# A change to a kernel

A Trainium2 kernel in raw Bass. Each change is traced through the code before it is run; then its result is given, and at the end why.

## The inputs

From the reference program:

~~~python
D_MODEL = 1024
BATCH = 1
SEQ = 256
DEPTH = 2
DEC_BATCH = 1
DEC_SEQ = 64
PAST_LEN = 128
CHUNK = 64
PLE_DIM = 256
D_FF = 2816
EPS = 1e-6
GLA_HEADS = 4
GLA_DK = D_MODEL // 2 // GLA_HEADS
GLA_DV = D_MODEL // GLA_HEADS
GLA_RANK = 16
GLA_TAU = 16.0
SWA_HEADS = 16
SWA_KV_HEADS = 4
SWA_GROUP = SWA_HEADS // SWA_KV_HEADS
SWA_HD = D_MODEL // SWA_HEADS
WINDOW = 128
WIN_CHUNKS = WINDOW // CHUNK
SPLITS = (D_MODEL, D_MODEL,
          GLA_HEADS * GLA_DK, GLA_HEADS * GLA_DK, GLA_HEADS * GLA_DV, GLA_HEADS * GLA_DV, GLA_RANK,
          SWA_HEADS * SWA_HD, SWA_KV_HEADS * SWA_HD, SWA_KV_HEADS * SWA_HD)
D_IN = sum(SPLITS)
kernel_name = 'hybrid_gla_swa_sink_macaron_stream_step'
_drawn_inputs = setup_inputs
def setup_inputs(seed: int = 0) -> dict:
    key = jax.random.key(seed)
    ks = jax.random.split(key, 32)
    nrm = jax.random.normal
    D = D_MODEL
    win = min(WINDOW, PAST_LEN)
    def gain(k, width):
        return 1.0 + 0.02 * nrm(k, (DEPTH, width), jnp.float32)
    return {
        'x_prompt': nrm(ks[0], (BATCH, SEQ, D), jnp.float32),
        'x_sample': nrm(ks[1], (DEC_BATCH, DEC_SEQ, D), jnp.float32),
        'p_prompt': nrm(ks[2], (DEPTH, BATCH, SEQ, PLE_DIM), jnp.float32),
        'p_sample': nrm(ks[3], (DEPTH, DEC_BATCH, DEC_SEQ, PLE_DIM), jnp.float32),
        'cache_swa_k': nrm(ks[4], (DEPTH, DEC_BATCH, win, SWA_KV_HEADS, SWA_HD), jnp.float32),
        'cache_swa_v': nrm(ks[5], (DEPTH, DEC_BATCH, win, SWA_KV_HEADS, SWA_HD), jnp.float32),
        'state_gla': 0.5 * nrm(ks[6], (DEPTH, DEC_BATCH, GLA_HEADS, GLA_DK, GLA_DV), jnp.float32),
        'g_ffn1': gain(ks[7], D),
        'w_ffn1_up': nrm(ks[8], (DEPTH, D, 2 * D_FF), jnp.float32) * D ** -0.5,
        'w_ffn1_down': nrm(ks[9], (DEPTH, D_FF, D), jnp.float32) * D_FF ** -0.5,
        'g_mix': gain(ks[10], D),
        'w_in': nrm(ks[11], (DEPTH, D, D_IN), jnp.float32) * D ** -0.5,
        'w_gla_a2': nrm(ks[12], (DEPTH, GLA_RANK, GLA_HEADS * GLA_DK), jnp.float32) * GLA_RANK ** -0.5,
        'b_gla_a': 0.01 * nrm(ks[13], (DEPTH, GLA_HEADS * GLA_DK), jnp.float32),
        'g_gla': gain(ks[14], GLA_HEADS * GLA_DV),
        'swa_sinks': 0.5 * nrm(ks[15], (DEPTH, SWA_HEADS), jnp.float32),
        'w_out': nrm(ks[16], (DEPTH, D, D), jnp.float32) * D ** -0.5,
        'g_ffn2': gain(ks[17], D),
        'w_ffn2_up': nrm(ks[18], (DEPTH, D, 2 * D_FF), jnp.float32) * D ** -0.5,
        'w_ffn2_down': nrm(ks[19], (DEPTH, D_FF, D), jnp.float32) * D_FF ** -0.5,
        'g_ple': gain(ks[20], D),
        'w_ple_gate': nrm(ks[21], (DEPTH, D, D), jnp.float32) * D ** -0.5,
        'w_ple': nrm(ks[22], (DEPTH, PLE_DIM, D), jnp.float32) * PLE_DIM ** -0.5,
        'g_final': 1.0 + 0.02 * nrm(ks[23], (D,), jnp.float32),
    }
def setup_inputs(seed=0):
    import zlib
    import numpy as np
    out = dict(_drawn_inputs(seed))
    spreads = {}
    factors = {'g_ffn1': 4.087,
     'b_gla_a': 8.0,
     'g_gla': 29.828,
     'swa_sinks': 64.0,
     'g_ffn2': 5.87,
     'g_ple': 64.0,
     'g_final': 8.417}
    for name, (base, spread) in spreads.items():
        noise = np.random.default_rng([zlib.crc32(name.encode()), seed]).standard_normal(out[name].shape)
        drawn = base * np.exp(spread * noise) if base else spread * noise
        out[name] = __import__('jax').numpy.asarray(drawn.astype(out[name].dtype))
    for name, factor in factors.items():
        out[name] = (out[name] * factor).astype(out[name].dtype)
    return out
~~~

## The kernel

This version passes the check below. Parts that the changes do not touch are left out, as marked.

~~~python
from contextlib import ExitStack
import concourse.bass as bass
from concourse import mybir
P = 128
D = 1024
DEPTH = 2
DFF = 2816
T_PROMPT, T_SAMPLE = 256, 64
T = T_PROMPT + T_SAMPLE
KD_ = D // P
FF = DFF // P
COLS = 256
EPS = 1e-6
HEADS, DK, DV, RANK, TAU = 4, 128, 256, 16, 16.0
KVH, HD, CACHE = 4, 64, 128
PLE = 256
C_GA, C_GB, C_QA, C_KA, C_VA, C_RA, C_LR, C_QB, C_KB, C_VB = (
    0, 1024, 2048, 2560, 3072, 4096, 5120, 5136, 6160, 6416)
MIX = ([("rank", C_LR)] + [("ka", C_KA + COLS * i) for i in range(2)] + [("qa", C_QA + COLS * i) for i in range(2)]
       + [("va", C_VA + COLS * i) for i in range(4)] + [("kb", C_KB), ("vb", C_VB)]
       + [("qb", C_QB + COLS * i) for i in range(4)] + [("ga", C_GA + COLS * i) for i in range(4)]
       + [("ra", C_RA + COLS * i) for i in range(4)] + [("gb", C_GB + COLS * i) for i in range(4)])
KIND = [k for k, _ in MIX]
FIRST = {k: KIND.index(k) for k in set(KIND)}
PAIRS = FF // 2
PARTS = [(0, 6), (6, 6), (12, 5), (17, 5)]
U1 = 0
D1 = U1 + 2 * PAIRS
W_MIX = D1 + 4 * len(PARTS)
W_OUT = W_MIX + len(MIX)
U2 = W_OUT + 4
D2 = U2 + 2 * PAIRS
W_PLE = D2 + 4 * len(PARTS)
W_PG = W_PLE + 1
UNITS = W_PG + 4
RAW_SLOTS, SPLIT_SLOTS = 4, 2
assert UNITS % RAW_SLOTS == 0 and UNITS % SPLIT_SLOTS == 0
def kept_by(w):
    return sum(k not in ("rank", "kb", "ra") for k in KIND[:w + 1])
HALVES = [64, 32, 16, 8, 4, 2, 1]
N_CONSTS = 8 + 3 + 2 * (2 * len(HALVES) - 1)
G_FFN1, G_MIX, G_FFN2, G_PLE, G_GLA, B_DECAY, VECS = 0, 8, 16, 24, 32, 40, 44
class Event:
    def __init__(self, sem, per_layer, start=0):
        self.sem, self.per_layer, self.start = sem, per_layer, start
    def __call__(self, layer, n):
        return self.sem, layer * self.per_layer + (n + self.start)
def trunk_kernel(nc, xT, peT, kcT, vc, s0, vecs, g_final, sinks,
# ... lines 49 to 51 left out
    ALU, ACT, AX = mybir.AluOpType, mybir.ActivationFunctionType, mybir.AxisListType
# ... lines 53 to 61 left out
    with ctx:
        def sb(name, shape, dt=fp32):
            return ctx.enter_context(nc.sbuf_tensor(name, shape, dt))
# ... lines 65 to 69 left out
        u_lo = sb("u_lo", [P, KD_ * T + 64], f32r)
        sq_acc = sb("sq_acc", [P, 2, T])
        sq = sb("sq", [P, 2, T])
        root = sb("root", [P, T])
        scale = sb("scale", [P, T])
        wide = sb("wide", [P, 2, T])
        ones = sb("ones", [P, P])
        ident = sb("ident", [P, P])
# ... lines 78 to 81 left out
        gfin = sb("gfin", [P, KD_])
        nsink = sb("nsink", [P, DEPTH * 16])
        eps = sb("eps", [P, 1])
        row_max = sb("row_max_t", [P, 2, 3])
        shift = sb("shift_t", [P, 2, 3])
        sink_d = sb("sink_d", [P, 2, 3])
        sums = sb("sums_t", [P, 2, 3])
        den = sb("den_t", [P, 2, 3])
        last_decay = sb("last_decay", [P, HEADS, 2])
        with ExitStack() as ffn:
            def fb(name, shape, dt=fp32):
                return ffn.enter_context(nc.sbuf_tensor(name, shape, dt))
            h_hi = fb("h_hi", [P, FF, T], f32r)
            h_lo = fb("h_lo", [P, FF, T], f32r)
            gate = fb("gate", [P, 2, T])
            h_wide = fb("h_wide", [P, 2, T])
            pe_raw = fb("pe_raw", [P, 2, T])
            pe_hi = fb("pe_hi", [P, 2, T], f32r)
            pe_lo = fb("pe_lo", [P, 2, T], f32r)
            ple = fb("ple", [P, KD_, T])
        mix = ExitStack()
        with mix:
            def mb(name, shape, dt=fp32):
                return mix.enter_context(nc.sbuf_tensor(name, shape, dt))
            qk = mb("qk", [P, 2 * HEADS * T + 64])
            bo = mb("bo", [P, KD_ * T])
            span = mb("span", [P, HEADS * T])
            wk = mb("wk", [P, HEADS * T + 64 + 3 * 512])
            vg = mb("vg", [P, 3 * HEADS * DV])
            s_prompt = mb("s_prompt", [P, HEADS, DV])
            s_sample = mb("s_sample", [P, HEADS, DV])
            qs = mb("qs", [P, KD_, T])
            kd = mb("kd", [P, KVH, T + CACHE])
            vs = mb("vs", [P, 3, KVH * HD])
            vs_shift = mb("vs_shift", [P, 2, KVH * HD])
            vcache = mb("vcache", [P, KVH * HD])
        q_gla = qk[:, 0:HEADS * T].rearrange("p (h t) -> p h t", h=HEADS)
        k_gla = qk[:, HEADS * T:2 * HEADS * T].rearrange("p (h t) -> p h t", h=HEADS)
        k_flat = qk[:, HEADS * T:2 * HEADS * T + 64]
        gate_a = qk[:, 0:KD_ * T].rearrange("p (c t) -> p c t", c=KD_)
        cum = bo[:, 0:HEADS * T].rearrange("p (h t) -> p h t", h=HEADS)
        o_gla = bo[:, :].rearrange("p (c t) -> p c t", c=KD_)
        span_h = span[:, :].rearrange("p (h t) -> p h t", h=HEADS)
        pair_flat = wk[:, 0:HEADS * T + 64]
        pair = wk[:, 0:HEADS * T].rearrange("p (h t) -> p h t", h=HEADS)
        k_rows = wk[:, HEADS * T + 64:].rearrange("p (t c) -> p t c", t=3)
        rank = wk[0:RANK, HEADS * T + 64:HEADS * T + 64 + T]
        wa2 = wk[0:RANK, HEADS * T + 64 + T:HEADS * T + 64 + T + HEADS * DK]
        probs = wk[:, 0:1024].rearrange("p (e c) -> p e c", e=2)
        probs_t = wk[:, 1024:2048].rearrange("p (e c) -> p e c", e=2)
        v_gla = vg[:, :].rearrange("p (t c) -> p t c", t=3)
        gate_b = vg[:, 0:KD_ * T].rearrange("p (c t) -> p c t", c=KD_)
        sets = [ctx.enter_context(nc.psum_tensor(f"set{i}", [P, 2, 512], fp32)) for i in range(2)]
        aux = ctx.enter_context(nc.psum_tensor("aux", [P, 4, 512], fp32))
        def ev(name, per_layer, start=0):
            return Event(ctx.enter_context(nc.semaphore(name)), per_layer, start)
        raw_loaded = [ev(f"raw_loaded{i}", 16 * UNITS // RAW_SLOTS) for i in range(RAW_SLOTS)]
        high_done = ev("high_done", UNITS)
        split_done = ev("split_done", UNITS, RAW_SLOTS)
        products_done = ev("products_done", UNITS, SPLIT_SLOTS)
        x_ready = ev("x_ready", 16, 2)
        sq_ready = ev("sq_ready", 16, 4)
        acc_ready = ev("acc_ready", 8, 2)
        norm_sum = ev("norm_sum", 4)
        norm_root = ev("norm_root", 4)
        norm_scale = ev("norm_scale", 4)
        u_wide = ev("u_wide", 40)
        u_high = ev("u_high", 40)
        u_ready = ev("u_ready", 40)
        silu_done = ev("silu_done", 2 * PAIRS)
        h_full = ev("h_full", 2 * PAIRS)
        h_high = ev("h_high", 2 * PAIRS)
        h_ready = ev("h_ready", 2 * PAIRS)
        pe_loaded = ev("pe_loaded", 16)
        pe_high = ev("pe_high", 1)
        pe_ready = ev("pe_ready", 1)
        ple_done = ev("ple_done", 3)
        ple_kept = ev("ple_kept", 4)
        pg_gate = ev("pg_gate", 4)
        pg_prod = ev("pg_prod", 4)
        mix_loaded = ev("mix_loaded", 16 * 5)
        stored = ev("stored", 16 * 8)
        mix_kept = ev("mix_kept", kept_by(len(MIX) - 1))
        kb_kept = ev("kb_kept", 4)
        ra_read = ev("ra_read", 4)
        ra_gate = ev("ra_gate", 4)
        ra_tanh = ev("ra_tanh", 4)
        oa_gated = ev("oa_gated", 4)
        ob_gated = ev("ob_gated", 4)
        rank_kept = ev("rank_kept", 1)
        pads_cleared = ev("pads_cleared", 2)
        v_half = ev("v_half", 5)
        logits = ev("logits", 1)
        logit_full = ev("logit_full", HEADS)
        logit_floor = ev("logit_floor", 1)
        logit_abs = ev("logit_abs", 1)
        logit_exp = ev("logit_exp", 1)
        logit_log = ev("logit_log", 1)
        cum_done = ev("cum_done", 3 * HEADS)
        diag_done = ev("diag_done", 1)
        diag_kept = ev("diag_kept", 1)
        span_done = ev("span_done", 2 * len(HALVES))
        span_exp = ev("span_exp", len(HALVES))
        pair_done = ev("pair_done", 2 * len(HALVES))
        level_done = ev("level_done", len(HALVES))
        level_kept = ev("level_kept", 2 * len(HALVES))
        carry_exp = ev("carry_exp", 1)
        q_carried = ev("q_carried", 1)
        key_span = ev("key_span", 2)
        key_exp = ev("key_exp", 1)
        k_carried = ev("k_carried", 1)
        last_exp = ev("last_exp", 1)
        keys_turned = ev("keys_turned", 1)
        keys_kept = ev("keys_kept", 1)
        keys_tail = ev("keys_tail", 1)
        state_sum = ev("state_sum", 3)
        state_first = ev("state_first", 1)
        state_new = ev("state_new", 2 * HEADS)
        gla_out = ev("gla_out", 2)
        gla_kept = ev("gla_kept", 2)
        gla_sq = ev("gla_sq", 2)
        gla_sum = ev("gla_sum", 2)
        gla_root = ev("gla_root", 2)
        gla_scale = ev("gla_scale", 2)
        gla_norm = ev("gla_norm", 8)
        v_shifted = ev("v_shifted", 3)
        p_zeroed = ev("p_zeroed", 1)
        scores_done = ev("scores_done", 8)
        max_done = ev("max_done", 32)
        shift_done = ev("shift_done", 8)
        sink_diff = ev("sink_diff", 8)
        probs_done = ev("probs_done", 64)
        sink_exp = ev("sink_exp", 8)
        den_done = ev("den_done", 8)
        recip_done = ev("recip_done", 8)
        scaled = ev("scaled", 24)
        turned = ev("turned", 8)
        turned_kept = ev("turned_kept", 16)
        turned_odd = ev("turned_odd", 16)
        heads_out = ev("heads_out", 8)
        heads_kept = ev("heads_kept", 8)
        consts = ev("consts", 0)
        loaded = ev("loaded", 0)
# ... lines 225 to 232 left out
        def _(sp):
            def load(layer, v, src, n_k, cols, extra=0, ahead=None):
                slot = v % RAW_SLOTS
                sp.wait_ge(*split_done(layer, v + extra - (RAW_SLOTS - 1)))
                if ahead is not None:
                    ahead(layer)
                dst = raw[slot][:, 0:n_k * cols].rearrange("p (k c) -> p k c", k=n_k)
                sp.dma_start(dst, src).then_inc(raw_loaded[slot].sem, 16)
            def load_up(layer, first, w):
                with sp.Fori(0, PAIRS // 2) as i:
                    for j in range(4):
                        c0 = DFF * (j % 2) + COLS * (j // 2)
                        load(layer, first + j, w[layer, :, :, bass.ds(i * (2 * COLS) + c0, COLS)], KD_, COLS, i * 4)
                for j in range(2):
                    c0 = DFF * j + COLS * (PAIRS - 1)
                    load(layer, first + 2 * (PAIRS - 1) + j, w[layer, :, :, c0:c0 + COLS], KD_, COLS)
            def load_down(layer, first, w):
                with sp.Fori(0, 4) as g:
                    for j, (k0, n) in enumerate(PARTS):
                        load(layer, first + j, w[layer, :, k0:k0 + n, bass.ds(g * COLS, COLS)], n, COLS, g * 4)
            def copy(dst, src, event, *waits):
                for wait in waits:
                    sp.wait_ge(*wait)
                sp.dma_start(dst, src).then_inc(event.sem, 16)
            def store_keys(layer):
                copy(pk[layer], kd[0:HD, :, T_PROMPT - P:T_PROMPT], stored, kb_kept(layer, 4), mix_loaded(layer, 80))
                copy(sk[layer, :, :, 0:CACHE - T_SAMPLE], kd[0:HD, :, T + T_SAMPLE:], stored)
                copy(sk[layer, :, :, CACHE - T_SAMPLE:], kd[0:HD, :, T_PROMPT:T], stored)
# ... lines 261 to 300 left out
            def const(ins):
                count[0] += 1
                ins.then_inc(consts.sem, 1)
            def after_const():
                pool.wait_ge(consts.sem, count[0])
# ... lines 306 to 335 left out
        def _(act):
            def high(layer, v, size=2048, extra=0):
                act.wait_ge(*raw_loaded[v % RAW_SLOTS](layer, 16 * (v // RAW_SLOTS + 1) + extra * 4))
                act.wait_ge(*products_done(layer, v + extra - (SPLIT_SLOTS - 1)))
                act.activation(w_hi[v % SPLIT_SLOTS][:, 0:size], raw[v % RAW_SLOTS][:, 0:size], ACT.Copy).then_inc(high_done.sem, 1)
            def square(layer, n, g):
                act.wait_ge(*x_ready(layer, 4 * (n - 1) + g + 1))
                if g == 0:
                    act.wait_ge(*norm_sum(layer, n))
                elif g >= 2:
                    act.wait_ge(*acc_ready(layer, 2 * (n - 1) + g - 1))
                dst = sq_acc if g == 0 else sq
                act.activation(dst[:, :, :], x[:, 2 * g:2 * g + 2, :], ACT.Square).then_inc(sq_ready.sem, 1)
            def norm(layer, n):
                act.wait_ge(*norm_sum(layer, n + 1))
                act.activation(root[:, :], aux[:, 0, 0:T], ACT.Sqrt, scale=1.0 / D, bias=eps[:, 0:1]).then_inc(norm_root.sem, 1)
                u0 = 8 * (n if n < 2 else n + 1)
                for c in range(KD_):
                    act.wait_ge(*u_wide(layer, u0 + c + 1))
                    act.activation(u_hi[:, c * T:(c + 1) * T], wide[:, c % 2, :], ACT.Copy).then_inc(u_high.sem, 1)
            def silu(layer, n, k=0):
                act.wait_ge(*h_full(layer, n))
                act.activation(gate[:, :, :], sets[k][:, :, 0:T], ACT.Silu).then_inc(silu_done.sem, 1)
            def hidden_high(layer, n, pair_index):
                act.wait_ge(*h_full(layer, n + 1))
                act.activation(h_hi[:, bass.ds(pair_index * 2, 2), :], h_wide[:, :, :], ACT.Copy).then_inc(h_high.sem, 1)
            def ffn(layer, first, f):
                high(layer, first + 1)
                with act.Fori(0, (PAIRS - 1) // 2) as i:
                    for j in range(2):
                        v = first + 2 * (j + 1)
                        high(layer, v, extra=i * 4)
                        silu(layer, f * PAIRS + i * 2 + j)
                        high(layer, v + 1, extra=i * 4)
                        hidden_high(layer, f * PAIRS + i * 2 + j, i * 2 + j)
                down = first + 2 * PAIRS
                sizes = [n * COLS for _, n in PARTS]
                high(layer, down, sizes[0])
                silu(layer, f * PAIRS + PAIRS - 1)
                high(layer, down + 1, sizes[1])
                hidden_high(layer, f * PAIRS + PAIRS - 1, PAIRS - 1)
                high(layer, down + 2, sizes[2])
                high(layer, down + 3, sizes[3])
# ... lines 379 to 385 left out
            def keep(layer, w):
# ... lines 387 to 396 left out
                elif kind == "qa":
                    act.activation(q_gla[:, 2 * i:2 * i + 2, :], src[:, :, 0:T], ACT.Copy, scale=DK ** -0.5).then_inc(mix_kept.sem, 1)
                elif kind in ("va", "vb"):
                    dst = v_gla[:, :, i * COLS:(i + 1) * COLS] if kind == "va" else vs[:, :, :]
                    act.activation(dst[:, 0:2, :], src[:, 0, :].rearrange("p (t c) -> p t c", t=2), ACT.Copy).then_inc(v_half.sem, 1)
                    act.activation(dst[:, 2, :], src[:, 1, 0:COLS], ACT.Copy).then_inc(mix_kept.sem, 1)
                elif kind == "qb":
                    act.activation(qs[:, 2 * i:2 * i + 2, :], src[:, :, 0:T], ACT.Copy).then_inc(mix_kept.sem, 1)
                elif kind == "ga":
                    if i == 0:
                        act.wait_ge(*k_carried(layer, 1))
                    act.activation(gate_a[:, 2 * i:2 * i + 2, :], src[:, :, 0:T], ACT.Tanh, scale=0.5).then_inc(mix_kept.sem, 1)
                elif kind == "ra":
                    if i > 0:
                        act.wait_ge(*ra_gate(layer, i))
                    act.activation(sq[:, :, :], src[:, :, 0:T], ACT.Tanh, scale=0.5).then_inc(ra_tanh.sem, 1)
                elif kind == "gb":
                    if i == 0:
                        act.wait_ge(*state_sum(layer, 3))
                    act.activation(gate_b[:, 2 * i:2 * i + 2, :], src[:, :, 0:T], ACT.Tanh, scale=0.5).then_inc(mix_kept.sem, 1)
            def level_exp(layer, i):
                act.wait_ge(*span_done(layer, 2 * i + 2))
                n = T_PROMPT if HALVES[i] == 64 else T
                act.activation(span_h[:, :, 0:n], span_h[:, :, 0:n], ACT.Exp, scale=1.0 / TAU).then_inc(span_exp.sem, 1)
            def attend(layer, w):
                if w == 2:
                    act.wait_ge(*logit_full(layer, HEADS))
                    act.activation(pair[:, :, :], span_h[:, :, :], ACT.Abs).then_inc(logit_abs.sem, 1)
                    act.wait_ge(*logit_abs(layer, 1))
                    act.activation(pair[:, :, :], pair[:, :, :], ACT.Exp, scale=-1.0).then_inc(logit_exp.sem, 1)
                    act.wait_ge(*logit_exp(layer, 1))
                    act.activation(pair[:, :, :], pair[:, :, :], ACT.Ln, bias=1.0).then_inc(logit_log.sem, 1)
                if w == 4:
                    level_exp(layer, 0)
                if w == 5:
                    level_exp(layer, 1)
                if 7 <= w < 7 + len(HALVES) - 2:
                    level_exp(layer, w - 5)
                if w == 12:
                    act.wait_ge(*pair_done(layer, 2 * len(HALVES)))
                    act.activation(span_h[:, :, P:T], cum[:, :, P:T], ACT.Exp, scale=1.0 / TAU).then_inc(carry_exp.sem, 1)
                if w == 13:
                    act.wait_ge(*key_span(layer, 2))
                    act.activation(span[:, :], span[:, :], ACT.Exp, scale=1.0 / TAU).then_inc(key_exp.sem, 1)
                    act.activation(last_decay[:, :, :], cum[:, :, 255:T:64], ACT.Exp, scale=1.0 / TAU).then_inc(last_exp.sem, 1)
                if w == 14:
                    act.wait_ge(*keys_turned(layer, 1))
                    act.activation(k_rows[:, 0:2, :], aux[:, 0:2, :], ACT.Copy).then_inc(keys_kept.sem, 1)
                    act.wait_ge(*state_sum(layer, 1))
                    act.activation(s_prompt[:, :, :], aux[:, 0:2, :].rearrange("p b (h v) -> p (b h) v", h=2), ACT.Copy).then_inc(state_first.sem, 1)
                if w in (15, 16):
                    r = w - 15
                    act.wait_ge(*gla_kept(layer, r + 1))
                    act.activation(span_h[:, :, :], o_gla[:, 4 * r:4 * r + 4, :], ACT.Square).then_inc(gla_sq.sem, 1)
                    act.wait_ge(*gla_sum(layer, r + 1))
                    if r == 1:
                        act.wait_ge(*gla_norm(layer, 4))
                    act.activation(wide[:, :, :], aux[:, 2 * r:2 * r + 2, 0:T], ACT.Sqrt, scale=1.0 / DV, bias=eps[:, 0:1]).then_inc(gla_root.sem, 1)
                if 19 <= w <= 26:
                    c = w - 19
                    act.wait_ge(*turned(layer, c + 1))
                    if c > 0:
                        act.wait_ge(*heads_out(layer, c))
                    act.activation(probs_t[:, 0, 0:320], aux[:, 2, 0:320], ACT.Copy).then_inc(turned_kept.sem, 1)
                    act.activation(probs_t[0:64, 0, 320:512], aux[0:64, 2, 320:512], ACT.Copy).then_inc(turned_kept.sem, 1)
                if 18 <= w <= 25:
                    c = w - 18
                    act.wait_ge(*shift_done(layer, c + 1))
                    if c == 0:
                        act.wait_ge(*p_zeroed(layer, 1))
                    act.wait_ge(*recip_done(layer, c))
                    for e in range(2):
                        for lo, hi, c0, c1, col in ((0, 64, 0, 64, 0), (64, P, 0, P, 0), (0, P, 128, 320, 1), (0, 64, 320, 512, 2)):
                            act.activation(probs[lo:hi, e, c0:c1], aux[lo:hi, e, c0:c1], ACT.Exp, scale=HD ** -0.5,
                                           bias=shift[lo:hi, e, col:col + 1], accum_out=sums[lo:hi, e, col:col + 1]).then_inc(probs_done.sem, 1)
                    act.wait_ge(*sink_diff(layer, c + 1))
                    act.activation(sink_d[:, :, :], sink_d[:, :, :], ACT.Exp).then_inc(sink_exp.sem, 1)
            act.wait_ge(loaded.sem, 64)
            act.activation(sq_acc[:, :, :], x[:, 0:2, :], ACT.Square).then_inc(sq_ready.sem, 1)
            for g in range(1, 4):
                if g > 1:
                    act.wait_ge(acc_ready.sem, g - 1)
                act.activation(sq[:, :, :], x[:, 2 * g:2 * g + 2, :], ACT.Square).then_inc(sq_ready.sem, 1)
            act.wait_ge(consts.sem, N_CONSTS)
            with act.Fori(0, DEPTH) as layer:
                high(layer, U1)
                norm(layer, 0)
                ffn(layer, U1, 0)
                high(layer, W_MIX, KD_ * P)
                square(layer, 1, 3)
                norm(layer, 1)
                for w in range(len(MIX)):
                    if w >= 1:
                        keep(layer, w - 1)
                    high(layer, W_MIX + w + 1)
                    attend(layer, w)
                keep(layer, len(MIX) - 1)
                for c in range(KD_):
                    act.wait_ge(*u_wide(layer, 16 + c + 1))
                    act.activation(u_hi[:, c * T:(c + 1) * T], wide[:, c % 2, :], ACT.Copy).then_inc(u_high.sem, 1)
                for j in range(4):
                    high(layer, W_OUT + j + 1)
                    square(layer, 2, j)
                norm(layer, 2)
                act.wait_ge(*stored(layer, 128))
                ffn(layer, U2, 1)
                act.wait_ge(*pe_loaded(layer, 16))
                act.activation(pe_hi[:, :, :], pe_raw[:, :, :], ACT.Copy).then_inc(pe_high.sem, 1)
                high(layer, W_PLE)
                square(layer, 3, 3)
                high(layer, W_PG)
                for c in range(4):
                    if c < 3:
                        act.wait_ge(*ple_done(layer, c + 1))
                    else:
                        act.wait_ge(*products_done(layer, W_PLE + 1))
                    act.activation(ple[:, 2 * c:2 * c + 2, :], sets[c % 2][:, :, 0:T], ACT.Copy).then_inc(ple_kept.sem, 1)
                    if c == 1:
                        norm(layer, 3)
                for j in range(4):
                    if j < 3:
                        high(layer, W_PG + j + 1)
                    act.wait_ge(*products_done(layer, W_PG + j + 1))
                    if j > 0:
                        act.wait_ge(*x_ready(layer, 12 + j))
                    act.activation(gate[:, :, :], sets[j % 2][:, :, 0:T], ACT.Sigmoid).then_inc(pg_gate.sem, 1)
                    square(layer, 4, j)
            act.wait_ge(final_sum.sem, 1)
            act.activation(root[:, :], aux[:, 0, 0:T], ACT.Sqrt, scale=1.0 / D, bias=eps[:, 0:1]).then_inc(final_root.sem, 1)
        @block.vector
        def _(dve):
            def low(layer, v, size=2048, extra=0):
                dve.wait_ge(*high_done(layer, v + extra + 1))
                s = v % SPLIT_SLOTS
                dve.tensor_tensor(w_lo[s][:, 0:size], raw[v % RAW_SLOTS][:, 0:size],
                                  w_hi[s][:, 0:size].bitcast(fp32), ALU.subtract).then_inc(split_done.sem, 1)
            def residual(layer, n, g, last_unit, factor):
                dve.wait_ge(*products_done(layer, last_unit + 1))
                xs = x[:, 2 * g:2 * g + 2, :]
                dve.scalar_tensor_tensor(out=xs, in0=sets[g % 2][:, :, 0:T], scalar=factor, in1=xs,
                                         op0=ALU.mult, op1=ALU.add).then_inc(x_ready.sem, 1)
            def add_squares(layer, n, g):
                dve.wait_ge(*sq_ready(layer, 4 * (n - 1) + g + 1))
                if g == 2:
                    dve.wait_ge(*acc_ready(layer, 2 * (n - 1) + 1))
                dve.tensor_tensor(sq_acc[:, :, :], sq_acc[:, :, :], sq[:, :, :], ALU.add).then_inc(acc_ready.sem, 1)
            def norm(layer, n):
                gain = [G_FFN1, G_MIX, G_FFN2, G_PLE][n]
# ... lines 545 to 548 left out
                def widen(c):
                    if c >= 2:
                        dve.wait_ge(*u_ready(layer, u0 + c - 1))
                    dve.scalar_tensor_tensor(out=wide[:, c % 2, :], in0=x[:, c, :],
                                             scalar=vec[:, bass.ds(layer * VECS + gain + c, 1)], in1=scale[:, :],
                                             op0=ALU.mult, op1=ALU.mult).then_inc(u_wide.sem, 1)
                widen(0)
                for c in range(KD_):
# ... lines 557 to 559 left out
                    cols = slice(c * T, (c + 1) * T)
                    dve.tensor_tensor(u_lo[:, cols], wide[:, c % 2, :], u_hi[:, cols].bitcast(fp32), ALU.subtract).then_inc(u_ready.sem, 1)
            def hidden(layer, n, up_unit, extra=0):
                dve.wait_ge(*silu_done(layer, n + 1))
                dve.wait_ge(*products_done(layer, up_unit + extra + 1))
                dve.wait_ge(*h_ready(layer, n))
                dve.tensor_tensor(h_wide[:, :, :], gate[:, :, :], sets[1][:, :, 0:T], ALU.mult).then_inc(h_full.sem, 1)
            def hidden_low(layer, n, pair_index):
                dve.wait_ge(*h_high(layer, n + 1))
                dst = bass.ds(pair_index * 2, 2)
                dve.tensor_tensor(h_lo[:, dst, :], h_wide[:, :, :], h_hi[:, dst, :].bitcast(fp32), ALU.subtract).then_inc(h_ready.sem, 1)
            def ffn(layer, first, f):
                low(layer, first + 1)
                with dve.Fori(0, (PAIRS - 1) // 2) as i:
                    for j in range(2):
                        v = first + 2 * (j + 1)
                        low(layer, v, extra=i * 4)
                        hidden(layer, f * PAIRS + i * 2 + j, v - 1, i * 4)
                        low(layer, v + 1, extra=i * 4)
                        hidden_low(layer, f * PAIRS + i * 2 + j, i * 2 + j)
                down = first + 2 * PAIRS
                sizes = [n * COLS for _, n in PARTS]
                low(layer, down, sizes[0])
                hidden(layer, f * PAIRS + PAIRS - 1, down - 1)
                low(layer, down + 1, sizes[1])
                hidden_low(layer, f * PAIRS + PAIRS - 1, PAIRS - 1)
                low(layer, down + 2, sizes[2])
                low(layer, down + 3, sizes[3])
# ... lines 588 to 596 left out
            def level_span(layer, i):
                half = HALVES[i]
                n = T_PROMPT if half == 64 else T
                if i > 0:
                    dve.wait_ge(*pair_done(layer, 2 * i))
                b = cum[:, :, 0:n].rearrange("p h (b w r) -> p h b w r", w=2, r=half)
                s = span_h[:, :, 0:n].rearrange("p h (b w r) -> p h b w r", w=2, r=half)
                ref = b[:, :, :, 0, half - 1:half].broadcast_to([P, HEADS, n // (2 * half), half])
                dve.tensor_tensor(s[:, :, :, 1, :], b[:, :, :, 1, :], ref, ALU.subtract).then_inc(span_done.sem, 1)
                dve.tensor_tensor(s[:, :, :, 0, :], ref, b[:, :, :, 0, :], ALU.subtract).then_inc(span_done.sem, 1)
            def level_pair(layer, i):
                half = HALVES[i]
                n = T_PROMPT if half == 64 else T
                dve.wait_ge(*span_exp(layer, i + 1))
                if i > 0:
                    dve.wait_ge(*level_done(layer, i))
                if i > 1:
                    dve.wait_ge(*level_kept(layer, 2 * i - 2))
                for side, src in ((1, q_gla), (0, k_gla)):
                    def halves(t):
                        return t[:, :, 0:n].rearrange("p h (b w r) -> p h b w r", w=2, r=half)[:, :, :, side, :]
                    dve.tensor_tensor(halves(pair), halves(src), halves(span_h), ALU.mult).then_inc(pair_done.sem, 1)
            def level_keep(layer, i):
                half = HALVES[i]
                n = T_PROMPT if half == 64 else T
                for j in range(2):
                    out = sT[:, 2 * j:2 * j + 2, 0:n].rearrange("p h (b w r) -> p h b w r", w=2, r=half)[:, :, :, 1, :]
                    src = aux[:, 2 * (i % 2) + j, 0:n].rearrange("p (h b r) -> p h b r", h=2, r=half)
                    m = masks[:, i, 0:n // 2].bitcast(u16).rearrange("p (o b r) -> p o b r", o=1, r=half)
                    dve.copy_predicated(out, m.broadcast_to([P, 2, n // (2 * half), half]), src).then_inc(level_kept.sem, 1)
            def attend(layer, w):
# ... lines 628 to 677 left out
                if w in (15, 16):
# ... lines 679 to 684 left out
                    dve.wait_ge(*gla_root(layer, r + 1))
                    dve.reciprocal(wide[:, :, :], wide[:, :, :]).then_inc(gla_scale.sem, 1)
                    dve.wait_ge(*gla_scale(layer, r + 1))
                    for c in range(4):
                        o = o_gla[:, 4 * r + c, :]
                        dve.scalar_tensor_tensor(out=o, in0=o, scalar=vec[:, bass.ds(layer * VECS + G_GLA + 4 * r + c, 1)],
                                                 in1=wide[:, c // 2, :], op0=ALU.mult, op1=ALU.mult).then_inc(gla_norm.sem, 1)
                if w == 17:
                    for t, s in ((0, s_prompt), (1, s_sample)):
# ... lines 694 to 698 left out
                    dve.tensor_copy(vs_shift[0:64, 0, :], vs[64:P, 0, :]).then_inc(v_shifted.sem, 1)
                    dve.tensor_copy(vs_shift[64:P, 0, :], vs[0:64, 1, :]).then_inc(v_shifted.sem, 1)
                    dve.tensor_copy(vs_shift[0:64, 1, :], vs[64:P, 1, :]).then_inc(v_shifted.sem, 1)
                    dve.memset(probs[0:64, :, 64:P], 0.0).then_inc(p_zeroed.sem, 1)
                if 19 <= w <= 26:
                    c = w - 19
                    dve.wait_ge(*turned(layer, c + 1))
                    if c > 0:
                        dve.wait_ge(*heads_out(layer, c))
                    dve.tensor_copy(probs_t[:, 1, 0:320], aux[:, 3, 0:320]).then_inc(turned_odd.sem, 1)
                    dve.tensor_copy(probs_t[0:64, 1, 320:512], aux[0:64, 3, 320:512]).then_inc(turned_odd.sem, 1)
                if 18 <= w <= 25:
                    c = w - 18
                    dve.wait_ge(*scores_done(layer, c + 1))
                    for lo, hi, c0, c1, col in ((0, 64, 0, 64, 0), (64, P, 0, P, 0), (0, P, 128, 320, 1), (0, 64, 320, 512, 2)):
                        dve.tensor_reduce(row_max[lo:hi, :, col:col + 1], aux[lo:hi, 0:2, c0:c1], AX.X, ALU.max).then_inc(max_done.sem, 1)
                    dve.wait_ge(*max_done(layer, 4 * c + 4))
                    if c > 0:
                        dve.wait_ge(*probs_done(layer, 8 * c))
                    minus_sink = nsink[:, bass.ds(layer * 16 + 2 * c, 2)].rearrange("p (e o) -> p e o", o=1).broadcast_to([P, 2, 3])
                    dve.scalar_tensor_tensor(out=shift[:, :, :], in0=row_max[:, :, :], scalar=-HD ** -0.5, in1=minus_sink,
                                             op0=ALU.mult, op1=ALU.min).then_inc(shift_done.sem, 1)
                    dve.wait_ge(*shift_done(layer, c + 1))
                    dve.tensor_tensor(sink_d[:, :, :], shift[:, :, :], minus_sink, ALU.subtract).then_inc(sink_diff.sem, 1)
                    dve.wait_ge(*probs_done(layer, 8 * c + 8))
                    dve.wait_ge(*sink_exp(layer, c + 1))
                    dve.tensor_tensor(den[:, :, :], sums[:, :, :], sink_d[:, :, :], ALU.add).then_inc(den_done.sem, 1)
                    dve.wait_ge(*den_done(layer, c + 1))
                    dve.reciprocal(den[:, :, :], den[:, :, :]).then_inc(recip_done.sem, 1)
                    dve.wait_ge(*recip_done(layer, c + 1))
                    for lo, hi, c0, c1, col in ((0, P, 0, P, 0), (0, P, 128, 320, 1), (0, 64, 320, 512, 2)):
                        pr = probs[lo:hi, :, c0:c1]
                        dve.tensor_tensor(pr, pr, den[lo:hi, :, col:col + 1].broadcast_to([hi - lo, 2, c1 - c0]), ALU.mult).then_inc(scaled.sem, 1)
                if 19 <= w <= 26:
                    c = w - 19
                    dve.wait_ge(*heads_out(layer, c + 1))
                    dve.tensor_copy(qs[:, c, :], aux[:, 2, 0:T]).then_inc(heads_kept.sem, 1)
            def keep(layer, w):
                kind = KIND[w]
                i = w - FIRST[kind]
                src = sets[(w - 1) % 2]
                if kind == "kb":
                    dve.wait_ge(*products_done(layer, W_MIX + w + 1))
                    for odd in range(2):
                        for dst in range(2):
                            dve.tensor_copy(kd[64 * dst:64 * dst + 64, odd:KVH:2, 0:T],
                                            src[64 * odd:64 * odd + 64, :, 0:T]).then_inc(kb_kept.sem, 1)
                elif kind == "ra":
                    dve.wait_ge(*ra_tanh(layer, i + 1))
                    dve.scalar_tensor_tensor(out=sq[:, :, :], in0=sq[:, :, :], scalar=1.0, in1=src[:, :, 0:T],
                                             op0=ALU.add, op1=ALU.mult).then_inc(ra_read.sem, 1)
                    dve.wait_ge(*ra_read(layer, i + 1))
                    g = gate_a[:, 2 * i:2 * i + 2, :]
                    dve.scalar_tensor_tensor(out=g, in0=g, scalar=1.0, in1=sq[:, :, :], op0=ALU.add, op1=ALU.mult).then_inc(ra_gate.sem, 1)
                    dve.wait_ge(*ra_gate(layer, i + 1))
                    dve.wait_ge(*gla_norm(layer, 8))
                    o = o_gla[:, 2 * i:2 * i + 2, :]
                    dve.scalar_tensor_tensor(out=o, in0=o, scalar=0.25, in1=g, op0=ALU.mult, op1=ALU.mult).then_inc(oa_gated.sem, 1)
                elif kind == "gb":
                    dve.wait_ge(*mix_kept(layer, kept_by(w)))
                    dve.wait_ge(*heads_kept(layer, 2 * i + 2))
                    g = gate_b[:, 2 * i:2 * i + 2, :]
                    dve.scalar_tensor_tensor(out=g, in0=g, scalar=1.0, in1=qs[:, 2 * i:2 * i + 2, :],
                                             op0=ALU.add, op1=ALU.mult).then_inc(ob_gated.sem, 1)
            dve.wait_ge(loaded.sem, 64)
            dve.memset(u_hi[:, KD_ * T:].bitcast(fp32), 0.0).then_inc(vec_init.sem, 1)
            dve.memset(u_lo[:, KD_ * T:].bitcast(fp32), 0.0).then_inc(vec_init.sem, 1)
            dve.memset(scale[:, 0:1], 0.0).then_inc(split_done.sem, RAW_SLOTS)
            dve.memset(root[:, 0:1], 0.0).then_inc(products_done.sem, SPLIT_SLOTS)
            dve.memset(wide[:, 0, 0:1], 0.0).then_inc(x_ready.sem, 2)
            dve.tensor_scalar(nsink[:, :], nsink[:, :], -1.0, None, ALU.mult).then_inc(vec_init.sem, 1)
            dve.wait_ge(vec_init.sem, 3)
            for g in (1, 2):
                dve.wait_ge(sq_ready.sem, g + 1)
                if g == 2:
                    dve.wait_ge(acc_ready.sem, 1)
                dve.tensor_tensor(sq_acc[:, :, :], sq_acc[:, :, :], sq[:, :, :], ALU.add).then_inc(acc_ready.sem, 1)
            dve.wait_ge(consts.sem, N_CONSTS)
            with dve.Fori(0, DEPTH) as layer:
                low(layer, U1)
                norm(layer, 0)
                ffn(layer, U1, 0)
                low(layer, W_MIX, KD_ * P)
                residual(layer, 1, 3, W_MIX - 1, 0.5)
                norm(layer, 1)
                for w in range(len(MIX)):
                    if w >= 1:
                        keep(layer, w - 1)
                    if w == 6:
                        dve.wait_ge(*diag_done(layer, 1))
                    low(layer, W_MIX + w + 1)
                    attend(layer, w)
                keep(layer, len(MIX) - 1)
                dve.wait_ge(*oa_gated(layer, 4))
                dve.wait_ge(*ob_gated(layer, 4))
                dve.wait_ge(*products_done(layer, W_OUT))
                def merge(c):
                    if c >= 2:
                        dve.wait_ge(*u_ready(layer, 16 + c - 1))
                    dve.scalar_tensor_tensor(out=wide[:, c % 2, :], in0=gate_b[:, c, :], scalar=0.5, in1=o_gla[:, c, :],
                                             op0=ALU.mult, op1=ALU.add).then_inc(u_wide.sem, 1)
                merge(0)
                for c in range(KD_):
                    if c + 1 < KD_:
                        merge(c + 1)
                    dve.wait_ge(*u_high(layer, 16 + c + 1))
                    cols = slice(c * T, (c + 1) * T)
                    dve.tensor_tensor(u_lo[:, cols], wide[:, c % 2, :], u_hi[:, cols].bitcast(fp32), ALU.subtract).then_inc(u_ready.sem, 1)
                for j in range(4):
                    low(layer, W_OUT + j + 1)
                    residual(layer, 2, j, W_OUT + j, 1.0)
                    if j in (2, 3):
                        add_squares(layer, 2, j - 1)
                norm(layer, 2)
                dve.wait_ge(*stored(layer, 128))
                ffn(layer, U2, 1)
                dve.wait_ge(*pe_high(layer, 1))
                dve.tensor_tensor(pe_lo[:, :, :], pe_raw[:, :, :], pe_hi[:, :, :].bitcast(fp32), ALU.subtract).then_inc(pe_ready.sem, 1)
                low(layer, W_PLE)
                residual(layer, 3, 3, W_PLE - 1, 0.5)
                low(layer, W_PG)
                norm(layer, 3)
                for j in range(4):
                    if j < 3:
                        low(layer, W_PG + j + 1)
                    dve.wait_ge(*pg_gate(layer, j + 1))
                    dve.wait_ge(*ple_kept(layer, j + 1))
                    e = ple[:, 2 * j:2 * j + 2, :]
                    dve.tensor_tensor(e, e, gate[:, :, :], ALU.mult).then_inc(pg_prod.sem, 1)
                    dve.wait_ge(*pg_prod(layer, j + 1))
                    xs = x[:, 2 * j:2 * j + 2, :]
                    dve.tensor_tensor(xs, xs, e, ALU.add).then_inc(x_ready.sem, 1)
                    if j in (2, 3):
                        add_squares(layer, 4, j - 1)
            dve.wait_ge(final_root.sem, 1)
            dve.reciprocal(scale[:, :], root[:, :]).then_inc(final_scale.sem, 1)
            dve.wait_ge(final_scale.sem, 1)
            for c in range(KD_):
                dve.scalar_tensor_tensor(out=x[:, c, :], in0=x[:, c, :], scalar=gfin[:, c:c + 1], in1=scale[:, :],
                                         op0=ALU.mult, op1=ALU.mult).then_inc(y_done.sem, 1)
        @block.tensor
        def _(pe):
            def product(out, lhs_hi, lhs_lo, rhs_hi, rhs_lo, start, stop, weights_move=False):
                pe.matmul(out, lhs_hi, rhs_hi, start=start, stop=False)
                pe.matmul(out, lhs_hi, rhs_lo, start=False, stop=False)
                return pe.matmul(out, lhs_lo, rhs_hi, start=False, stop=stop)
# ... lines 845 to 857 left out
            def unit_by_token(layer, v, dst, middle=None):
                pe.wait_ge(*split_done(layer, v + 1))
                s = v % SPLIT_SLOTS
                for t in range(3):
                    if middle is not None and t == 1:
                        middle()
                    out = dst[:, 0, t * COLS:(t + 1) * COLS] if t < 2 else dst[:, 1, 0:COLS]
                    for k in range(KD_):
                        tok = slice(k * T + t * P, k * T + (t + 1) * P)
                        w = slice(k * COLS, (k + 1) * COLS)
                        mm = product(out, u_hi[:, tok], u_lo[:, tok], w_hi[s][:, w], w_lo[s][:, w], k == 0, k == KD_ - 1)
                mm.then_inc(products_done.sem, 1)
            def u_of(t):
                return lambda k: t[:, k * T:(k + 1) * T]
            def into(n):
                return lambda m: sets[n][:, m, 0:T]
            def sum_squares(sem_wait_acc, sem_wait_sq, done):
                pe.wait_ge(*sem_wait_acc)
                for m in range(2):
                    pe.matmul(aux[:, 0, 0:T], ones[:, :], sq_acc[:, m, :], start=m == 0, stop=False)
                pe.wait_ge(*sem_wait_sq)
                for m in range(2):
                    mm = pe.matmul(aux[:, 0, 0:T], ones[:, :], sq[:, m, :], start=False, stop=m == 1)
                mm.then_inc(done.sem, 1)
            def norm(layer, n):
                sum_squares(acc_ready(layer, 2 * n), sq_ready(layer, 4 * n), norm_sum)
            def fresh_u(layer, n):
                return lambda k: pe.wait_ge(*u_ready(layer, 8 * n + k + 1))
            def ffn(layer, first, f, n_u):
                for j in range(2):
                    unit(layer, first + j, into(j), u_of(u_hi), u_of(u_lo), before=fresh_u(layer, n_u) if j == 0 else None)
                with pe.Fori(1, PAIRS) as p:
                    pe.wait_ge(*silu_done(layer, f * PAIRS + p))
                    unit(layer, first, into(0), u_of(u_hi), u_of(u_lo), extra=p * 2)
                    pe.wait_ge(*h_full(layer, f * PAIRS + p))
                    unit(layer, first + 1, into(1), u_of(u_hi), u_of(u_lo), extra=p * 2)
                down = first + 2 * PAIRS
                n = 1 if f == 0 else 3
                with pe.Fori(0, 2) as i:
                    for b in range(2):
                        pe.wait_ge(*h_ready(layer, f * PAIRS + PAIRS - 1))
                        pe.wait_ge(*(silu_done if b == 0 else h_full)(layer, (f + 1) * PAIRS))
                        pe.wait_ge(*x_ready(layer, 4 * (n - 1) + i * 2 + b - 1))
                        for q, (k0, cnt) in enumerate(PARTS):
                            if q == 3:
                                pe.wait_ge(*h_ready(layer, (f + 1) * PAIRS))
                            unit(layer, down + 4 * b + q, into(b), lambda k: h_hi[:, k0 + k, :], lambda k: h_lo[:, k0 + k, :],
                                 n_k=cnt, first=q == 0, last=q == 3, extra=i * 8)
            def wait_kept(layer, w):
                kind = KIND[w]
                if kind == "kb":
                    pe.wait_ge(*kb_kept(layer, 4))
                elif kind == "ra":
                    pe.wait_ge(*ra_read(layer, w - FIRST["ra"] + 1))
                else:
                    pe.wait_ge(*mix_kept(layer, kept_by(w)))
# ... lines 914 to 959 left out
            def state_products(layer, t, bank):
                rows = T_SAMPLE if t == 2 else P
                for h in range(HEADS):
                    mm = pe.matmul(aux[:, bank + h // 2, (h % 2) * DV:(h % 2 + 1) * DV], k_rows[0:rows, t, h * DK:(h + 1) * DK],
                                   v_gla[0:rows, t, h * DV:(h + 1) * DV], start=True, stop=True)
                mm.then_inc(state_sum.sem, 1)
            def gla_products(layer, r):
                for n in range(4):
                    h, c0 = 2 * r + n // 2, (n % 2) * P
                    v = h * DV + c0
                    out = aux[:, n, :]
                    pe.matmul(out[:, 0:P], v_gla[:, 0, v:v + P], sT[:, h, 0:P], start=True, stop=True)
                    pe.matmul(out[:, P:2 * P], v_gla[:, 1, v:v + P], sT[:, h, P:2 * P], start=True, stop=False)
                    pe.matmul(out[:, P:2 * P], s_prompt[:, h, c0:c0 + P], pair[:, h, P:2 * P], start=False, stop=True)
                    pe.matmul(out[:, 2 * P:T], v_gla[0:64, 2, v:v + P], sT[0:64, h, 2 * P:T], start=True, stop=False)
                    mm = pe.matmul(out[:, 2 * P:T], s_sample[:, h, c0:c0 + P], pair[:, h, 2 * P:T], start=False, stop=True)
                mm.then_inc(gla_out.sem, 1)
            def gla_sums(layer, r):
                pe.wait_ge(*gla_kept(layer, r + 1))
                pe.wait_ge(*gla_sq(layer, r + 1))
                for n in range(2):
                    for c in range(2):
                        mm = pe.matmul(aux[:, 2 * r + n, 0:T], ones[:, :], span_h[:, 2 * n + c, :], start=c == 0, stop=c == 1)
                mm.then_inc(gla_sum.sem, 1)
            def within(layer, w):
                if w == 14:
                    pe.wait_ge(*keys_kept(layer, 1))
                    state_products(layer, 0, 0)
                if w in (15, 16):
                    gla_sums(layer, w - 15)
                if w == 17:
                    pe.wait_ge(*gla_root(layer, 2))
                    state_products(layer, 2, 2)
                if 19 <= w <= 26:
                    heads(layer, w - 19)
# ... lines 995 to 1095 left out
def kernel(**inputs):
# ... lines 1097 to 1100 left out
    def chunks(v):
        return np.moveaxis(v.reshape(*v.shape[:-1], -1, P), -1, -2)
    def columns(prompt, sample):
        both = np.concatenate([prompt, sample], axis=-2)
        return np.moveaxis(chunks(both), -3, -1)
# ... lines 1106 to 1123 left out
    for name, v in ins.items():
        v = np.ascontiguousarray(v)
        arrays[name] = v
        aps.append(nc.dram_tensor(name, v.shape, mybir.dt.from_np(v.dtype), kind="ExternalInput").ap())
    for name, shape in outs.items():
        aps.append(nc.dram_tensor(name, shape, mybir.dt.float32, kind="ExternalOutput").ap())
# ... lines 1130 to 1139 left out
~~~

## The check

Each version is built for the chip and then run in the instruction-level simulator with its race detector on. The run must end, and the outputs must be finite and agree with the reference within bounds. A version can fail by a data race, a semaphore race, a deadlock, NaN or inf, wrong values, a read of memory that it has not written, or a refusal by the build. The simulator fills memory that was never written with NaN and refuses most reads of bytes that still belong to an earlier tile.

## Change 1, to the kernel above

~~~diff
--- before.py
+++ after.py
@@ -149,9 +149,9 @@
         u_high = ev("u_high", 40)
         u_ready = ev("u_ready", 40)
         silu_done = ev("silu_done", 2 * PAIRS)
-        h_full = ev("h_full", 2 * PAIRS)
+        h_full = ev("h_full", 2 * PAIRS, 1)
         h_high = ev("h_high", 2 * PAIRS)
-        h_ready = ev("h_ready", 2 * PAIRS)
+        h_ready = ev("h_ready", 2 * PAIRS, 1)
         pe_loaded = ev("pe_loaded", 16)
         pe_high = ev("pe_high", 1)
         pe_ready = ev("pe_ready", 1)
@@ -464,7 +464,8 @@
                     act.wait_ge(*shift_done(layer, c + 1))
                     if c == 0:
                         act.wait_ge(*p_zeroed(layer, 1))
-                    act.wait_ge(*recip_done(layer, c))
+                    if c > 0:
+                        act.wait_ge(*recip_done(layer, c))
                     for e in range(2):
                         for lo, hi, c0, c1, col in ((0, 64, 0, 64, 0), (64, P, 0, P, 0), (0, P, 128, 320, 1), (0, 64, 320, 512, 2)):
                             act.activation(probs[lo:hi, e, c0:c1], aux[lo:hi, e, c0:c1], ACT.Exp, scale=HD ** -0.5,
@@ -766,6 +767,8 @@
             dve.memset(scale[:, 0:1], 0.0).then_inc(split_done.sem, RAW_SLOTS)
             dve.memset(root[:, 0:1], 0.0).then_inc(products_done.sem, SPLIT_SLOTS)
             dve.memset(wide[:, 0, 0:1], 0.0).then_inc(x_ready.sem, 2)
+            dve.memset(sq_acc[:, 0, 0:1], 0.0).then_inc(h_full.sem, 1)
+            dve.memset(sq[:, 0, 0:1], 0.0).then_inc(h_ready.sem, 1)
             dve.tensor_scalar(nsink[:, :], nsink[:, :], -1.0, None, ALU.mult).then_inc(vec_init.sem, 1)
             dve.wait_ge(vec_init.sem, 3)
             for g in (1, 2):
~~~

### Trace

1. The diff, hunk by hunk.
 - `h_full` and `h_ready` get `start` 1, so every wait on them asks for one more.
 - In ACT's `attend`, the wait `recip_done(layer, c)` is issued only for c > 0.
 - Two VectorE memsets are added before the vec_init wait: `sq_acc[:, 0, 0:1]` increments `h_full`, and `sq[:, 0, 0:1]` increments `h_ready`.

2. Counts on `h_full`. `Event.__call__` returns `layer * per_layer + (n + self.start)`, with per_layer 22.
 - First trip: `silu(0, 0)` waits for 1, which the memset supplies. `hidden_high(0, 0)` waits for 2, supplied by the memset plus the first `hidden`.
 - Middle trip: PE at layer 0, f=0, p=5 waits for 6, so five products and the memset.
 - Last: PE's `h_full(layer, (f + 1) * PAIRS)` with layer 1, f=1 waits for 22 + 22 + 1 = 45. The increments are 1 + 44 = 45.
 The meaning of each wait is unchanged and no total falls short.

3. Counts on `h_ready`. `hidden(0, 0)` waits for 1, from the memset. At layer 1, f=1, `h_ready(layer, (f + 1) * PAIRS)` asks 45 and 1 + 44 increments arrive. Could a second incrementer make a wait ambiguous? The memset and every later increment of both semaphores come from VectorE, whose queue is strict FIFO. The first `hidden` also sits behind long chains of waits (`high_done`, `silu_done`, `products_done`), so the initial increment is in well before. Some lines of `ffn` are left out, but the printed waits use the Event call.

4. The removed wait. At c = 0, `recip_done(layer, 0)` was 0 for layer 0, which always holds, and 8 for layer 1. Is the 8 still implied? ACT first does `act.wait_ge(*shift_done(layer, c + 1))`, value 9 in layer 1. VectorE issues that ninth `shift` only after, in layer 0, `dve.wait_ge(*recip_done(layer, c + 1))` with c = 7, value 8. The order therefore follows transitively, and layer 0 loses nothing. For c = 1 to 7 the wait is as before. The earlier readers of `probs`, `sums` and `sink_d` from layer 0 are behind ACT by a whole layer of handshakes. This place closes.

5. The memset operands. Both tiles are fp32 in SBUF, with 128 partitions and one column; that is a legal VectorE write. The earlier starters use `scale`, `root` and `wide`. Are `sq_acc` and `sq` equally idle at this moment? ACT's stream before the loop reads:
 `act.wait_ge(loaded.sem, 64)`
 `act.activation(sq_acc[:, :, :], x[:, 0:2, :], ACT.Square).then_inc(sq_ready.sem, 1)`
 and then, for g = 1, with no wait at all, `act.activation(sq[:, :, :], x[:, 2:4, :], ACT.Square)`.
 So they are in use immediately.

6. Ordering of the two writers of `sq_acc`. VectorE waits `loaded.sem` for 64, does two memsets of the u pads, three starters on `scale`, `root` and `wide`, then writes `sq_acc[:, 0, 0:1]`. ACT waits for the same 64 and writes all of `sq_acc`, including column 0 of plane 0. ACT waits for nothing from VectorE before that write, as its first `acc_ready` wait comes at g = 2. VectorE's first `sq_ready` wait, `dve.wait_ge(sq_ready.sem, g + 1)`, comes after the memsets. Two engines write the same bytes with no path either way. The engines run in parallel and synchronise only through semaphores, as the Trainium skill says in its architecture overview.

7. `sq` likewise. ACT's g = 1 square follows its g = 0 square with only its own queue before it. VectorE's memset of `sq[:, 0, 0:1]` follows the other memset. Again neither side waits for the other. If the memset lands late, token 0's square from chunk 0 or chunk 2 becomes 0 and the first norm sum is short in that column; if it lands early, ACT overwrites it harmlessly. The conflict exists on every schedule, whatever the values.

8. Could an older starter conceal this? `root` is first written by ACT in `norm`, after `norm_sum`, behind `acc_ready`, which VectorE increments after its starters. `scale` is VectorE's own, and `wide` is read by ACT after `u_wide`. Those are ordered; only the two new targets are written by ACT in its opening instructions.

9. Weighing. The shifted counts balance and the dropped wait is implied, so no hang and no semaphore race appears. The first fault met is the unordered double write of column 0 of `sq_acc`, then of `sq`, both at the start of the run and without dependence on timing for a race detector. Wrong values would be a possible consequence only on some schedules. The forecast is a data race.

Verdict before the run: it fails with a data race (chance of passing: 4 in 100).

### Result

The version failed with a data race.

~~~text
RaceCondition: Single-core race (core 0)
WRITE(sq_acc) without proper synchronization with prior op WRITE(sq_acc) which is DVE instruction #6, but this WRITE is only synchronized with DVE instructions through #0.
Prior Instruction I-1912 : DVE Memset out=[dt.float32@sq_acc_set:[[640, 128], [1, 1]]] mode=Const constant=0  update:S[h_full]++1
Current Instruction I-723 : ACT Activation wait:S[loaded]>=64 out=[dt.float32@sq_acc_set:[[640, 128], [1, 640]]] in=[dt.float32@x_set:[[2560, 128], [1, 640]], 0, 1, 0] func=ActivationFunctionType.Square  update:S[sq_ready]++1
~~~

## Trying a fix

Step 6 found this: DVE instruction #6, the `h_full` starter on `sq_acc`, and ACT's opening Square share only `loaded` >= 64, while ACT is synchronized with DVE through #0. The second starter repeats the slip on `sq`, as step 7 shows. Both need targets no other engine touches yet: column 1 of `scale` and `root`.

~~~diff
--- before.py
+++ after.py
@@ -768,6 +768,6 @@
             dve.memset(root[:, 0:1], 0.0).then_inc(products_done.sem, SPLIT_SLOTS)
             dve.memset(wide[:, 0, 0:1], 0.0).then_inc(x_ready.sem, 2)
-            dve.memset(sq_acc[:, 0, 0:1], 0.0).then_inc(h_full.sem, 1)
-            dve.memset(sq[:, 0, 0:1], 0.0).then_inc(h_ready.sem, 1)
+            dve.memset(scale[:, 1:2], 0.0).then_inc(h_full.sem, 1)
+            dve.memset(root[:, 1:2], 0.0).then_inc(h_ready.sem, 1)
             dve.tensor_scalar(nsink[:, :], nsink[:, :], -1.0, None, ALU.mult).then_inc(vec_init.sem, 1)
             dve.wait_ge(vec_init.sem, 3)
~~~

ACT first writes `root` after `norm_sum`, which follows VectorE's later `acc_ready` increments, so that write is ordered behind the starter. `scale` is next written by VectorE after ACT's root. Column 1 is disjoint from the older starters' column 0, so no new overlap arises. Both counts still start at 1 and end at 45. The remaining risk is a left-out early use of either tile or a hidden count fault, which is small. Chance of passing: 94 in 100.

The patched version passed the check.

The pass confirms that `scale[:, 1:2]` and `root[:, 1:2]` are safe targets in the simulator; the patched version was not run on a chip. The patch cures both unordered writes, gives up neither an overlap nor a part of the change, and adds no wait. That VectorE next writes `scale` after ACT's `root` rests on left-out lines of VectorE's `norm`. That the first `norm_sum` comes behind `acc_ready` rests partly on the left-out lines in which TensorE calls its printed `norm`. The two moved memsets were run only together.

## Why change 1 failed

Waiting for the same `loaded` count orders each engine behind the loads, not one engine behind the other. Before the change the starters wrote only `scale`, `root` and `wide`, which ACT's opening squares leave alone, so these lines needed no further order.

A chip is exposed too: the Trainium skill's architecture overview calls unsynced concurrent access to the same memory a real hazard. How often a late memset would zero token 0's squares was not run.

The trace in hindsight. The forecast was right. Steps 5 and 6 decided it, and the message confirms the `sq_acc` pair; both hold. Step 7 names the pair on `sq`, which no message reports, since the run stopped at the first; the patched version moves that memset as well. Its pass bears out, in the simulator only, the shifted `h_full` and `h_ready` counts of steps 2 and 3 and the removed `recip_done` wait of step 4, since the repair leaves all three in place. Step 3 leaned partly on left-out lines of `ffn` and said so.

To carry over. When a dummy instruction is added only to give a semaphore its starting count, check the bytes it writes against every access by another engine that no chain of waits orders before or after it. The other engines' opening instructions come first in that check.
